# A change to a kernel

A Trainium2 kernel in raw Bass for eight cores. Each change is traced through the code before it is run; then its result is given, and at the end why.

## The inputs

From the reference program:

~~~python
D_MODEL = 1024
BATCH = 8
SEQ = 2048
DEPTH = 2
DEC_BATCH = 128
DEC_SEQ = 1
PAST_LEN = 16384
N_EVEN = (DEPTH + 1) // 2
N_ODD = DEPTH // 2
EPS = 1e-6
MEM_LEN = 256
X_HEADS = 4
X_HEAD_DIM = D_MODEL // X_HEADS
D_A = D_MODEL // 2
CONV_A_W = 31
D_B = D_MODEL // 2
POOL_WINDOWS = (2, 4, 8, 16)
MAX_POOL = 16
POOL_GROUP_DIM = D_B // len(POOL_WINDOWS)
D_C = D_MODEL // 2
C_HEADS = 4
C_HEAD_DIM = D_C // C_HEADS
CHUNK = 128
D_D = D_MODEL // 2
CONV_D_W = 3
D_FF = ((8 * D_MODEL + 3 * 256 - 1) // (3 * 256)) * 256
def setup_inputs(seed: int = 0) -> dict:
    key = jax.random.key(seed)
    ks = iter(jax.random.split(key, 40))
    f_in_even = 2 * D_A + D_B
    f_in_odd = 2 * D_C + 3 * D_D
    return {
        'x_prompt': _nrm(next(ks), (BATCH, SEQ, D_MODEL), 1.0),
        'x_sample': _nrm(next(ks), (DEC_BATCH, DEC_SEQ, D_MODEL), 1.0),
        'mem_prompt': _nrm(next(ks), (BATCH, MEM_LEN, D_MODEL), 1.0),
        'state_convA': _nrm(next(ks), (N_EVEN, DEC_BATCH, CONV_A_W - 1, D_A), 0.5),
        'state_poolB': _nrm(next(ks), (N_EVEN, DEC_BATCH, MAX_POOL - 1, D_B), 1.0),
        'state_convD': _nrm(next(ks), (N_ODD, DEC_BATCH, CONV_D_W - 1, D_D), 0.5),
        'cache_mem_k': _nrm(next(ks), (DEPTH, DEC_BATCH, MEM_LEN, X_HEADS, X_HEAD_DIM), 1.0),
        'cache_mem_v': _nrm(next(ks), (DEPTH, DEC_BATCH, MEM_LEN, X_HEADS, X_HEAD_DIM), 1.0),
        'norm_mix': 1.0 + _nrm(next(ks), (DEPTH, D_MODEL), 0.01),
        'norm_x': 1.0 + _nrm(next(ks), (DEPTH, D_MODEL), 0.01),
        'norm_ffn': 1.0 + _nrm(next(ks), (DEPTH, D_MODEL), 0.01),
        'norm_final': 1.0 + _nrm(next(ks), (D_MODEL,), 0.01),
        'w_in_even': _nrm(next(ks), (N_EVEN, D_MODEL, f_in_even), D_MODEL ** -0.5),
        'conv_a_w': _nrm(next(ks), (N_EVEN, CONV_A_W, D_A), CONV_A_W ** -0.5),
        'conv_a_b': _nrm(next(ks), (N_EVEN, D_A), 0.01),
        'ln_a_g': 1.0 + _nrm(next(ks), (N_EVEN, D_A), 0.01),
        'ln_a_b': _nrm(next(ks), (N_EVEN, D_A), 0.01),
        'pool_b_w': _nrm(next(ks), (N_EVEN, len(POOL_WINDOWS), POOL_GROUP_DIM, POOL_GROUP_DIM), POOL_GROUP_DIM ** -0.5),
        'pool_b_scale': 1.0 + _nrm(next(ks), (N_EVEN, D_B), 0.1),
        'w_out_even': _nrm(next(ks), (N_EVEN, D_A + D_B, D_MODEL), (D_A + D_B) ** -0.5),
        'w_in_odd': _nrm(next(ks), (N_ODD, D_MODEL, f_in_odd), D_MODEL ** -0.5),
        'ln_c_g': 1.0 + _nrm(next(ks), (N_ODD, D_C), 0.01),
        'ln_c_b': _nrm(next(ks), (N_ODD, D_C), 0.01),
        'ws_c': _nrm(next(ks), (N_ODD, C_HEADS, CHUNK, CHUNK), CHUNK ** -0.5),
        'bs_c': 1.0 + _nrm(next(ks), (N_ODD, C_HEADS, CHUNK), 0.01),
        'conv_d_w': _nrm(next(ks), (N_ODD, CONV_D_W, D_D), CONV_D_W ** -0.5),
        'w_out_odd': _nrm(next(ks), (N_ODD, D_C + D_D, D_MODEL), (D_C + D_D) ** -0.5),
        'wq_x': _nrm(next(ks), (DEPTH, D_MODEL, D_MODEL), D_MODEL ** -0.5),
        'wk_x': _nrm(next(ks), (DEPTH, D_MODEL, D_MODEL), D_MODEL ** -0.5),
        'wv_x': _nrm(next(ks), (DEPTH, D_MODEL, D_MODEL), D_MODEL ** -0.5),
        'wo_x': _nrm(next(ks), (DEPTH, D_MODEL, D_MODEL), D_MODEL ** -0.5),
        'w_gate': _nrm(next(ks), (DEPTH, D_MODEL, D_FF), D_MODEL ** -0.5),
        'w_up': _nrm(next(ks), (DEPTH, D_MODEL, D_FF), D_MODEL ** -0.5),
        'w_down': _nrm(next(ks), (DEPTH, D_FF, D_MODEL), D_FF ** -0.5),
    }
~~~

## The kernel

This version passes the check below. Parts that the changes do not touch are left out, as marked.

~~~python
import numpy as np
import concourse.bass as bass
import concourse.mybir as mybir
from concourse.bass_utils import run_bass_kernel_spmd
from contextlib import ExitStack
F32 = mybir.dt.float32
BF16 = mybir.dt.bfloat16
I32 = mybir.dt.int32
ALU = mybir.AluOpType
AF = mybir.ActivationFunctionType
AX = mybir.AxisListType
NCORE = 8
D = 1024
SEQ = 2048
NS = 16
DFF = 2816
EPS = 1e-6
S = "s"
# ... lines 19 to 24 left out
def g_first(g):
    return FFN[g][0][0]
def g_len(g):
    return sum(n for _, n in FFN[g])
KVH = [(0, 0, 0), (0, 0, 1), (0, 1, 0), (0, 1, 1), (1, 0, 0), (1, 0, 1), (1, 1, 0), (1, 1, 1)]
KVBUF = (0, 1, 2, 0, 1, 2, 2, 2)
SEMS = [
    "d_r1", "d_w4", "d_mem", "d_wsf", "d_bs", "d_w00", "d_poolw", "d_hista", "d_histb", "d_histd", "d_xs0", "d_xs1", "d_xsmp",
    "d_win", "d_wout", "d_kvw0", "d_kvw1", "d_kvw2", "d_stg0", "d_stg1", "d_kre", "d_vre", "d_z4", "d_wq", "d_wo",
    "d_kv0", "d_kv1", "d_kv2", "d_gu0", "d_gu1", "d_dn0", "d_dn1", "d_oc", "d_od0", "d_od1", "d_wodd", "d_gc",
# ... lines 35 to 45 stand in the diff
    def __init__(self):
        self.value = {}
        self.bank_of = {}
        self.before = {}
        self.after = {}
        self.sem = {}
        self.start()
    def start(self):
        self.n = dict.fromkeys(SEMS, 0)
        self.turn = 0
        self.held = set()
        self.last = [None] * 8
    def tick(self, kind, key, by=1, frees=None):
        self.n[kind] += by
        self.value[kind, key] = self.n[kind]
        if frees is not None:
            self.after.setdefault(frees, {})[kind] = self.n[kind]
        return self.sem.get(kind), by
    def land(self, kind, key):
        return self.tick(kind, key, 16)
    def bank(self, key, hold=False):
        while self.turn % 8 in self.held:
            self.turn += 1
        b = self.turn % 8
        self.turn += 1
        if hold:
            self.held.add(b)
        self.bank_of[key] = b
        self.before[key] = self.last[b]
        self.last[b] = key
        return b
    def drop(self, key):
        self.held.discard(self.bank_of[key])
    def freed(self, key):
        return list(self.after.get(self.before[key], {}).items())
class Engine:
# ... lines 82 to 85 left out
    def wait_ge(self, kind, key):
        self.wait_value(kind, self.t.value[kind, key] if self.e.real else self.t.value.get((kind, key), 1))
    def wait_value(self, kind, v):
        if self.seen.get(kind, 0) < v:
            self.seen[kind] = v
            self.e.wait_ge(self.t.sem.get(kind), v)
    def bank(self, key, hold=False):
        b = self.t.bank(key, hold)
        for kind, v in self.t.freed(key):
            self.wait_value(kind, v)
        return b
class Dry:
    real = False
    def then_inc(self, sem, by):
        return self
    def wait_ge(self, sem, v):
        return self
# ... lines 103 to 105 left out
    memset = affine_select = iota = reciprocal = tensor_reduce = bn_stats = bn_aggr = dma_start = op
# ... lines 107 to 121 left out
def build_program():
    nc = bass.Bass("TRN2", target_bir_lowering=False)
    def din(name, shape):
        return nc.dram_tensor(name, list(shape), F32, kind="ExternalInput").ap()
    def dout(name, shape):
        return nc.dram_tensor(name, list(shape), F32, kind="ExternalOutput").ap()
    x_p = din("x_p", [SEQ, D]); x_s = din("x_s", [NS, D]); mem = din("mem", [256, D])
    st_a = din("st_a", [NS, 30, 512]); st_b = din("st_b", [NS, 15, 512]); st_d = din("st_d", [NS, 2, 512])
    ck = din("ck", [2, NS, 256, D]); cv = din("cv", [2, NS, 256, D])
# ... lines 131 to 144 left out
    with ExitStack() as es:
        T = Table()
# ... lines 147 to 154 left out
        ident_f = sbt("ident_f", [128, 128], F32)
        ident_b = sbt("ident_b", [128, 128], BF16)
# ... lines 157 to 163 left out
        bsH = sbt("bsH", [1, 512], BF16)
# ... lines 165 to 177 left out
        qS = sbt("qS", [128, 8, NS], BF16)
# ... lines 179 to 191 left out
        W = sbt("W", [128, WW], F32)
        pb = [es.enter_context(nc.psum_tensor("pb%d" % i, [128, 512], F32)) for i in range(8)]
        def av(region, off, shape, dt):
            n = 1
            for s in shape[1:]:
                n *= s
            words = n if dt in (F32, I32) else (n + 1) // 2
            w0 = off // 4
            ap = region[0:shape[0], w0:w0 + words]
            if dt != F32:
                ap = ap.bitcast(dt)
            if len(shape) >= 3:
                names = "abcdef"[:len(shape) - 1]
                kw = {names[i]: shape[i + 1] for i in range(1, len(names))}
                ap = ap.rearrange("p (%s) -> p %s" % (" ".join(names), " ".join(names)), **kw)
            return ap
        def bf(b):
            return pb[b][:, :].bitcast(BF16)
        def bk(key):
            return pb[T.bank_of[key]]
# ... lines 212 to 217 left out
        Wout_e = av(slots, 24576, [128, 8, D], BF16)
# ... lines 219 to 236 left out
        memf = av(hA, S3, [128, 2, D], F32)
# ... lines 238 to 243 left out
        R2 = av(W, 20992, [128, 128], F32)
        wsf = av(W, 21504, [128, 4, 128], F32)
        bsF = av(W, 23552, [1, 512], F32)
        ii = av(W, 25600, [128, 16], I32)
        mask32 = av(W, 25664, [128, 32], F32)
        m32b = av(W, 25792, [128, 32], F32)
        Wq = av(slots, 0, [128, 8, D], BF16)
        PT = av(slots, 16384, [128, 8, 512], BF16)
        oT = av(slots, 24576, [128, 8, 512], BF16)
        Wo = av(slots, 32768, [128, 8, D], BF16)
# ... lines 254 to 267 stand in the diff
        dn = [av(slots, 24576 + 12288 * i, [128, 6, D], BF16) for i in range(2)]
        WC = av(slots, 0, [128, 8, D], BF16)
        gC = av(slots, 16384, [128, 512], F32)
        bC = av(slots, 18432, [128, 512], F32)
        WD = [av(slots, 24576 + 12288 * i, [128, 8, 3, 256], BF16) for i in range(2)]
        Wout_o = av(hA, S3, [128, 8, D], BF16)
        u_sb = av(W, 6144, [128, 4, 512], F32)
        vt = [av(W, 14336 + 2048 * i, [128, 512], F32) for i in range(2)]
        vb = av(W, 18432, [128, 4, 512], BF16)
        yTo = av(W, 22528, [128, 8, 512], BF16)
        gd = av(W, 30720, [128, 4, 514], F32)
        toko = [av(W, 38944 + 2048 * i, [128, 512], F32) for i in range(2)]
        ys = [av(W, 35008 + 4096 * i, [128, D], F32) for i in range(2)]
# ... lines 281 to 284 left out
        def x_ready(n, t):
            if n == "mix0":
                return "a_x", t
            o = {"x0": "m0", "ffn0": "a0", "x1": "m1", "ffn1": "a1"}.get(n)
# ... lines 289 to 291 left out
        def h_free(n, t):
# ... lines 293 to 295 left out
            if n[0] == "x":
                if t >= 2:
                    return "m_q", (l, t - 2, 7)
                return ("m_even", (t + 2, 3, "z")) if l == 0 else ("m_odd", (t + 2, 3, "b"))
            if n[:3] == "ffn":
                return ("m_q", (l, t + 2, 7)) if t < 2 else None
            if n == "mix1":
                return ("m_u", (0, 21, t)) if t < 2 else ("m_odd", (t - 2, 3, "b"))
            return "m_u", (1, 21, t)
        def sp_prog(p):
            e = p.e
            def rows(r0, src, n):
                e.dma_start(out=R1[r0:r0 + n, :], in_=src.rearrange("(c p) -> c p", p=128)).then_inc(*T.land("d_r1", r0))
# ... lines 309 to 354 left out
            p.wait_ge("m_u", (0, len(UNITS) - 1, S))
# ... lines 356 to 360 left out
            p.wait_ge("v_vt", (3, 3))
            e.dma_start(out=o_pc[:, :], in_=vt[1]).then_inc(*T.land("d_ov0", 0))
            p.wait_ge("a_tok", "pd")
# ... lines 364 to 390 left out
        def sp_stg(p, h):
            l, i, hf = KVH[h]
            for mc in range(2):
                p.wait_ge("a_stg", (h, mc))
                p.e.dma_start(out=(o_pk, o_pv)[i][l, mc * 128:(mc + 1) * 128, hf * 512:(hf + 1) * 512], in_=stg[mc]).then_inc(*T.land("d_stg%d" % mc, (h, mc)))
        def sp_y(p, t):
            e = p.e
            if t == S:
                p.wait_ge("a_y", (S, 0, 1))
                e.dma_start(out=y_s[:, :], in_=ys[1][0:NS, :]).then_inc(*T.land("d_oy1", S))
                return
            for s in range(4):
                p.wait_ge("a_y", (t, s, 1))
                e.dma_start(out=y_p[t * 512 + s * 128:t * 512 + (s + 1) * 128, :], in_=ys[s % 2]).then_inc(*T.land("d_oy%d" % (s % 2), (t, s)))
        def pool_prog(p):
            e = p.e
            def select(ap, pattern, mult, base, op):
                e.affine_select(out=ap, in_=ap, pattern=pattern, compare_op=op, fill=0.0, base=base,
                                channel_multiplier=mult).then_inc(*T.tick("p_const", "s%d" % T.n["p_const"]))
# ... lines 410 to 438 left out
            pool_w(p, Wout_e, w_out_even[0], 0, 1024, "d_wout", 0)
# ... lines 440 to 443 left out
            pool_w(p, Wq, wq_x[0], 0, 1024, "d_wq", 0)
# ... lines 445 to 447 left out
            p.wait_ge("m_d", (0, 2, S))
            pool_wd(p, 0)
            p.wait_ge("m_u", (0, len(UNITS) - 1, S))
            pool_w(p, WC, w_in_odd[0], 0, 1024, "d_oc", 0)
            pool_w(p, Wout_o, w_out_odd[0], 0, 1024, "d_wodd", 0)
            p.wait_ge("m_d", (0, 3, 3, 7))
            pool_wd(p, 1)
            pool_kre(p, 1)
            p.wait_ge("m_oddu", (3, 3))
            pool_w(p, Wq, wq_x[1], 0, 1024, "d_wq", 1)
            pool_attn(p, 1)
            pool_ffn(p, 1)
        def pool_w(p, dst, src, lo, hi, kind, key):
            src = src.rearrange("(k p) f -> p k f", p=128)
            for k0 in range(0, 8, 2):
                p.e.dma_start(out=dst[:, k0:k0 + 2, :], in_=src[:, k0:k0 + 2, lo:hi]).then_inc(*T.land(kind, key))
        def pool_kvw(p, h):
# ... lines 465 to 469 left out
            src = (wk_x, wv_x)[i][l].rearrange("(k p) f -> p k f", p=128)
            p.e.dma_start(out=kvw[b], in_=src[:, :, hf * 512:(hf + 1) * 512]).then_inc(*T.land("d_kvw%d" % b, h))
        def pool_wd(p, i):
            src = w_in_odd[0].rearrange("(k p) f -> p k f", p=128)
            for k in range(3):
                lo = 1024 + k * 512 + i * 256
                p.e.dma_start(out=WD[i][:, :, k, :], in_=src[:, :, lo:lo + 256]).then_inc(*T.land("d_od%d" % i, k))
        def pool_kre(p, l):
            e = p.e
            last = 3 if l == 0 else 7
            for mc in range(2):
                p.wait_ge("d_stg%d" % mc, (last, mc))
            if l == 0:
                p.wait_ge("m_x", (3, 3, 1))
            else:
                p.wait_ge("m_o", (0, 3, 7))
            e.dma_start(out=Vp[:], in_=o_pk[l].rearrange("(c p) f -> p c f", p=128)).then_inc(*T.land("d_kre", l))
            p.wait_ge("m_kt", l)
# ... lines 488 to 509 stand in the diff
                pool_cache(p, l, "v", n)
            p.wait_ge("m_o", (l, 3, 7))
            pool_gu(p, l, 1)
            for n in (7, 8):
                pool_cache(p, l, "v", n)
            p.wait_ge("m_out", ("a%d" % l, 3, 7))
            pool_dn(p, l, 0)
            for n in range(9, NS):
                pool_cache(p, l, "v", n)
        def pool_gu(p, l, u):
            g, f, n = UNITS[u]
            if u == 0:
                p.wait_ge("m_q", (l, 3, 7))
            if u >= 2:
                p.wait_ge("m_u", (l, u - 2, S))
            for j, w in enumerate((w_gate, w_up)):
                src = w[l].rearrange("(k p) f -> p k f", p=128)
                p.e.dma_start(out=gu[u % 2][j][:, :, 0:n * 128], in_=src[:, :, f * 128:(f + n) * 128]).then_inc(*T.land("d_gu%d" % (u % 2), (l, u, j)))
        def pool_dn(p, l, g):
            f, n = g_first(g), g_len(g)
            if g == 1:
                p.wait_ge("m_out", ("a%d" % l, S))
            elif g:
                p.wait_ge("m_d", (l, g - 2, S))
# ... lines 534 to 546 left out
        def pe_prog(p):
# ... lines 548 to 552 left out
            b = p.bank("prm")
            e.transpose(out=pb[b][:, 0:128], in_=R1, identity=ident_f[:]).then_inc(*T.tick("m_prm", "prm"))
            pe_rms(p, "mix0", 0)
            p.wait_ge("d_w4", 7)
            b = p.bank("w4")
            e.transpose(out=pb[b][:, 0:128], in_=R2, identity=ident_f[:]).then_inc(*T.tick("m_prm", "w4"))
            p.wait_ge("d_xsmp", 0)
            b = p.bank(("x", S))
            for kc in range(8):
                i = e.transpose(out=pb[b][:, kc * NS:(kc + 1) * NS], in_=xs_s()[:, kc * 128:(kc + 1) * 128], identity=ident_f[0:NS, 0:NS])
# ... lines 563 to 565 left out
            for kc in range(8):
                b = p.bank(("mem", kc))
                for mc in range(2):
                    i = e.transpose(out=pb[b][:, mc * 128:(mc + 1) * 128], in_=memf[:, mc, kc * 128:(kc + 1) * 128], identity=ident_f[:])
                i.then_inc(*T.tick("m_mem", kc))
            p.wait_ge("p_wsf", 0)
            for h in range(4):
                b = p.bank(("ws", h))
                e.transpose(out=pb[b][:, 0:128], in_=wsf[:, h, :], identity=ident_f[:]).then_inc(*T.tick("m_prm", ("ws", h)))
# ... lines 575 to 713 left out
        def pe_conv(p, t):
# ... lines 715 to 717 left out
            for c in range(4):
                b = p.bank(("conv", t, c))
                for q in range(8):
                    for j in range(4):
                        i = p.e.matmul(pb[b][32 * j:32 * j + 32, :], lhsT=CW[:, q * 16 + 4 * c + j, :], rhs=Z4[:, c, j, 4 * q:4 * q + 512], start=q == 0, stop=q == 7,
                                       tile_position=(0, 32 * j))
# ... lines 724 to 746 left out
        def pe_out(p, n, w, src, t, part=(0, 8)):
# ... lines 748 to 778 left out
        def pe_q(p, l, t, lo, hi):
            if lo == 0:
                p.wait_ge("v_h", ("x%d" % l, t))
            for fc in range(lo, hi):
                proj(p, ("q", l, t, fc), lambda kc: Wq[:, kc, fc * 128:(fc + 1) * 128], hT[t % 2]).then_inc(*T.tick("m_q", (l, t, fc)))
        def pe_attn(p, l, mixer_out, ln_last):
            e = p.e
            sample = pe_attn_sample(p, l)
            def scores(t, s):
                tk = slice(s * 128, (s + 1) * 128)
                p.wait_ge("a_q", (l, t, 7))
                p.wait_ge("a_kt", l)
                b = [p.bank(("s", l, t, s, i), hold=True) for i in range(2)]
                for h in range(4):
                    i = group(p, pb[b[h // 2]][:, (h % 2) * 256:(h % 2) * 256 + 256], [(qT[:, 2 * h + dc, tk], KT[:, 2 * h + dc, :]) for dc in range(2)])
                    if h % 2:
                        i.then_inc(*T.tick("m_s", (l, t, s, h // 2)))
            def transposed(t, s):
                for i in range(2):
                    T.drop(("s", l, t, s, i))
                p.wait_ge("v_pn", (l, t, s))
# ... lines 800 to 804 left out
                i.then_inc(*T.tick("m_pt", (l, t, s)))
            def filler(t, part):
                if part < 2:
# ... lines 808 to 810 left out
                    else:
                        if t == 1 and part == 0:
                            p.wait_ge("d_wo", l)
                        pe_out(p, "a%d" % l, Wo, oT, t - 1, r)
                elif t < 3:
# ... lines 816 to 823 left out
            proj_sample(p, ("qs", l), [lambda kc, f0=f0: Wq[:, kc, f0:f0 + 128] for f0 in range(0, 1024, 128)]).then_inc(*T.tick("m_q", (l, S)))
            for t in PT4:
                scores(t, 0)
                scores(t, 1)
# ... lines 828 to 830 left out
                scores(t, 2)
# ... lines 832 to 838 left out
                scores(t, 3)
# ... lines 840 to 849 left out
                p.wait_ge("a_pt", (l, t, 3))
                if t == 0:
                    p.wait_ge("d_vre", l)
                for e_ in range(8):
                    b = p.bank(("o", l, t, e_))
                    group(p, pb[b][:, :], [(Vp[:, mc, e_ * 128:(e_ + 1) * 128], PT[:, 2 * (e_ // 2) + mc, :]) for mc in range(2)]).then_inc(*T.tick("m_o", (l, t, e_)))
# ... lines 856 to 858 left out
            pe_out(p, "a%d" % l, Wo, oT, 3)
# ... lines 860 to 866 left out
            for _ in sample:
                pass
            pe_out_sample(p, "a%d" % l, Wo, oS)
            pe_down(p, l, 0, 0)
            pe_rms(p, "ffn%d" % l, S)
            pe_down(p, l, 0, 1)
            for u in range(2):
                pe_gu_sample(p, l, u)
            for t in (2, 3, S):
# ... lines 876 to 914 stand in the diff
                    T.drop(("so", l))
                yield
            p.wait_ge("a_sot", l)
            b = p.bank(("sot", l))
            for kc in range(8):
                i = e.transpose(out=bf(b)[:, kc * NS:(kc + 1) * NS], in_=q_tm[:, kc * 128:(kc + 1) * 128], identity=ident_b[0:NS, 0:NS])
            i.then_inc(*T.tick("m_sot", l))
            yield
        def unit_of(f):
            return [u for u, (g, f0, n) in enumerate(UNITS) if f0 <= f < f0 + n][0]
        def pe_gu(p, l, f, t):
# ... lines 926 to 929 left out
            for j, kind in enumerate("gu"):
                proj(p, (kind, l, f, t), lambda kc: gu[u % 2][j][:, kc, q * 128:(q + 1) * 128], hT[t]).then_inc(*T.tick("m_" + kind, (l, f, t)))
        def pe_gu_sample(p, l, u):
            n = UNITS[u][2]
            p.wait_ge("v_h", ("ffn%d" % l, S))
            proj_sample(p, ("gus", l, u), [lambda kc, j=j, q=q: gu[u % 2][j][:, kc, q * 128:(q + 1) * 128] for j in range(2) for q in range(n)]).then_inc(
                *T.tick("m_u", (l, u, S)))
        def pe_down(p, l, g, t):
            n = g_len(g)
            p.wait_ge("d_dn%d" % (g % 2), (l, g))
            p.wait_ge("v_act", (l, g_first(g) + n - 1, t))
            if t == S:
                b = p.bank(("ds", l, g))
                for oc in range(8):
                    i = group(p, pb[b][:, oc * NS:(oc + 1) * NS], [(dn[g % 2][:, j, oc * 128:(oc + 1) * 128], actS[:, j, :]) for j in range(n)])
                i.then_inc(*T.tick("m_d", (l, g, S)))
                return
            for oc in range(8):
                b = p.bank(("d", l, g, t, oc))
                group(p, pb[b][:, :], [(dn[g % 2][:, j, oc * 128:(oc + 1) * 128], act[:, j, t, :]) for j in range(n)]).then_inc(*T.tick("m_d", (l, g, t, oc)))
# ... lines 950 to 980 left out
        def pe_y(p, t):
            e = p.e
            p.wait_ge("v_h", ("fin", t))
            if t == S:
                for kq in range(2):
# ... lines 986 to 988 left out
                    i.then_inc(*T.tick("m_y", (S, 0, kq)))
                return
            for s in range(4):
                for kq in range(2):
# ... lines 993 to 995 left out
                    i.then_inc(*T.tick("m_y", (t, s, kq)))
        def pe_uv_sample(p):
            p.wait_ge("v_h", ("mix1", S))
            proj_sample(p, "uvs", [lambda kc, f0=f0: WC[:, kc, f0:f0 + 128] for f0 in range(0, 1024, 128)]).then_inc(*T.tick("m_oddu", S))
        def pe_v(p, t):
            h = hT[t % 2]
            p.wait_ge("v_h", ("mix1", t))
            for s in range(4):
                b = p.bank(("v", t, s))
                group(p, pb[b][:, :], [(h[:, kc, s * 128:(s + 1) * 128], WC[:, kc, 512:1024]) for kc in range(8)]).then_inc(*T.tick("m_v", (t, s)))
        def pe_u(p, t):
            for c in range(4):
                proj(p, ("u", "o", t, c), lambda kc: WC[:, kc, c * 128:(c + 1) * 128], hT[t % 2]).then_inc(*T.tick("m_oddu", (t, c)))
# ... lines 1009 to 1166 left out
        def act_conv(p, t):
            e = p.e
            for c in range(4):
# ... lines 1170 to 1174 left out
                bias = prm[:, C_AB + c:C_AB + c + 1]
# ... lines 1176 to 1201 left out
        def act_ln_sample(p, n, src, dst, func, gcol_, bcol, after):
# ... lines 1203 to 1209 left out
            e.activation(out=mS[1][:], in_=b[:, 0:NS], func=AF.Copy).then_inc(*T.tick("a_lnt", (n, S, "mu"), frees=("lns", n)))
            p.wait_ge("v_lnt", (n, S))
            e.activation(out=mS[0][:], in_=mS[0][:], func=AF.Ln, bias=eps_t[:, 0:1], scale=1.0).then_inc(*T.tick("a_lnt", (n, S, "ln")))
            p.wait_ge("a_lnt", (n, S, "ln"))
            e.activation(out=mS[0][:], in_=mS[0][:], func=AF.Exp, scale=-0.5).then_inc(*T.tick("a_lnt", (n, S, "rs")))
            p.wait_ge("v_lny", (n, S))
            for c in range(4):
                e.activation(out=dst(c), in_=src[:, c, :], func=func, scale=prm[:, gcol_ + c:gcol_ + c + 1], bias=prm[:, bcol + c:bcol + c + 1]).then_inc(
                    *T.tick("a_lny", (n, S, c)))
        def act_tok(p, key, stage, nrow, after=None):
            p.wait_ge("m_tok", key)
            if after is not None:
                p.wait_ge(*after)
            p.e.activation(out=stage[0:nrow, :], in_=bk(("tok", key))[0:nrow, :], func=AF.Copy).then_inc(*T.tick("a_tok", key, frees=("tok", key)))
        def act_q(p, l, t, lo, hi):
            for fc in range(lo, hi):
                p.wait_ge("m_q", (l, t, fc))
                if l and t == 0 and fc == 0:
                    p.wait_ge("v_yg", (3, 3))
                p.e.activation(out=qT[:, fc, :], in_=bk(("q", l, t, fc))[:, :], func=AF.Identity, scale=0.0625).then_inc(*T.tick("a_q", (l, t, fc), frees=("q", l, t, fc)))
        def act_attn(p, l, ln_last):
            e = p.e
            sample = act_attn_sample(p, l)
            def probs(t, s):
                r = s % 2
                p.wait_ge("v_max", (l, t, s))
                if s >= 2 or t:
                    p.wait_ge("v_pn", (l, t, s - 2) if s >= 2 else (l, t - 1, s + 2))
# ... lines 1238 to 1242 left out
                for h in range(4):
                    e.activation(out=Pun[r][:, h, :], in_=bk(("s", l, t, s, h // 2))[:, (h % 2) * 256:(h % 2) * 256 + 256], func=AF.Exp,
                                 bias=sm2[r][:, h:h + 1], scale=1.0, accum_out=sm2[r][:, 4 + h:5 + h]).then_inc(*T.tick("a_p", (l, t, s, h), frees=("s", l, t, s, h // 2)))
            def transposed(t, s):
                p.wait_ge("m_pt", (l, t, s))
                e.activation(out=PT[:, :, s * 128:(s + 1) * 128], in_=bf(T.bank_of["pt", l, t, s]).rearrange("p (a t) -> p a t", t=128), func=AF.Copy).then_inc(
                    *T.tick("a_pt", (l, t, s), frees=("pt", l, t, s)))
# ... lines 1250 to 1257 left out
            p.wait_ge("m_q", (l, S))
            e.activation(out=qS[:], in_=bk(("qs", l))[:, 0:8 * NS].rearrange("p (a t) -> p a t", t=NS), func=AF.Identity, scale=0.0625).then_inc(
                *T.tick("a_q", (l, S), frees=("qs", l)))
            ln_last()
            for t in PT4:
# ... lines 1263 to 1286 left out
                for e_ in range(8):
                    p.wait_ge("m_o", (l, t, e_))
                    e.activation(out=oT[:, e_, :], in_=bk(("o", l, t, e_))[:, :], func=AF.Copy).then_inc(*T.tick("a_o", (l, t, e_), frees=("o", l, t, e_)))
# ... lines 1290 to 1295 left out
            act_rstd(p, "ffn%d" % l, 3)
            next(sample, None)
            for f, t in ((1, 2), (2, 0), (2, 1), (0, 3), (2, 2), (1, 3), (2, 3), (3, 0), (3, 1), (3, 2), (3, 3)):
                act_silu(p, l, f, t)
                next(sample, None)
            for _ in sample:
                pass
            act_sq(p, "ffn%d" % l, S)
            act_rstd(p, "ffn%d" % l, S)
            for u in range(2):
# ... lines 1306 to 1322 stand in the diff
            p.wait_ge("m_so", (l, NS - 1))
            for h in range(4):
                e.activation(out=q_tm[:, h * 256:(h + 1) * 256], in_=bk(("so", l))[32 * h:32 * h + 16, 0:256], func=AF.Copy).then_inc(*T.tick("a_sot", l, frees=("so", l)))
            p.wait_ge("m_sot", l)
            e.activation(out=oS[:], in_=bf(T.bank_of["sot", l])[:, 0:8 * NS].rearrange("p (a t) -> p a t", t=NS), func=AF.Copy).then_inc(*T.tick("a_o", (l, S), frees=("sot", l)))
            yield
        def silu_buf(p):
            i = p.silus
            p.silus += 1
            return av(hA, 24576 + 2048 * (i % 2), [128, 512], F32) if i < 4 else sg[i % 2]
        def act_silu(p, l, f, t):
# ... lines 1334 to 1336 left out
            if len(p.before) >= 2:
                p.wait_ge("v_act", p.before[-2])
            p.wait_ge("m_g", (l, f, t))
            p.e.activation(out=silu_buf(p), in_=bk(("g", l, f, t))[:, :], func=AF.Silu).then_inc(*T.tick("a_silu", (l, f, t), frees=("g", l, f, t)))
            p.before.append((l, f, t))
        def act_silu_sample(p, l, u):
            n = UNITS[u][2]
            p.wait_ge("m_u", (l, u, S))
            if u:
                p.wait_ge("v_act", (l, u - 1, "us"))
            p.e.activation(out=sgS[:, 0:n, :], in_=bk(("gus", l, u))[:, 0:n * NS].rearrange("p (c t) -> p c t", t=NS), func=AF.Silu).then_inc(*T.tick("a_silu", (l, u, S)))
# ... lines 1348 to 1374 left out
        def act_y(p, t):
            for s in range(4 if t != S else 1):
                n = 128 if t != S else NS
                dst = ys[s % 2] if t != S else ys[1]
                for kq in range(2):
                    p.wait_ge("m_y", (t, s, kq))
                    if kq == 0 and t != S:
                        if s >= 2 or t:
                            p.wait_ge("d_oy%d" % (s % 2), (t, s - 2) if s >= 2 else (t - 1, s + 2))
                        elif s == 1:
                            p.wait_ge("d_oy1", S)
                    p.e.activation(out=dst[0:n, kq * 512:(kq + 1) * 512], in_=bk(("y", t, s, kq))[0:n, :], func=AF.Copy).then_inc(
                        *T.tick("a_y", (t, s, kq), frees=("y", t, s, kq)))
        def act_uv_sample(p):
            b = bk("uvs")
            p.wait_ge("m_oddu", S)
            p.e.activation(out=aS[0][:], in_=b[:, 0:64].rearrange("p (c t) -> p c t", t=NS), func=AF.Copy).then_inc(*T.tick("a_vs", "u"))
            p.e.activation(out=aS[1][:], in_=b[:, 64:128].rearrange("p (c t) -> p c t", t=NS), func=AF.Copy).then_inc(*T.tick("a_vs", "v", frees="uvs"))
        def act_v(p, t):
            for s in range(4):
                m = smv[s % 2]
                p.wait_ge("v_vst", (t, s))
                p.e.activation(out=m[:, 10:11], in_=m[:, 9:10], func=AF.Ln, bias=eps_t[:, 0:1], scale=1.0).then_inc(*T.tick("a_vr", (t, s, "ln")))
                p.wait_ge("a_vr", (t, s, "ln"))
                p.e.activation(out=m[:, 10:11], in_=m[:, 10:11], func=AF.Exp, scale=-0.5).then_inc(*T.tick("a_vr", (t, s)))
        def act_u(p, t):
            for c in range(4):
                p.wait_ge("m_oddu", (t, c))
                if t:
                    p.wait_ge("v_yg", (t - 1, c))
                p.e.activation(out=u_sb[:, c, :], in_=bk(("u", "o", t, c))[:, :], func=AF.Copy).then_inc(*T.tick("a_u", (t, c), frees=("u", "o", t, c)))
        def act_chb(p, t):
            for c in range(4):
                p.wait_ge("m_odd", (t, c, "c"))
                if c or t:
                    p.wait_ge("v_gd", (t, c - 1) if c else (t - 1, 3))
                p.e.activation(out=tmp0, in_=bk(("od", t, c, "c"))[:, :], func=AF.Copy).then_inc(*T.tick("a_gc", (t, c), frees=("od", t, c, "c")))
        def dve_prog(p):
            e = p.e
            p.wait_ge("p_const", "all")
            e.tensor_copy(out=ident_b[:], in_=ident_f[:]).then_inc(*T.tick("v_const", "id"))
            e.tensor_copy(out=invc[:], in_=ii).then_inc(*T.tick("v_const", "ii"))
            e.tensor_tensor(out=mask32, in0=ident_f[:, 0:32], in1=ident_f[:, 32:64], op=ALU.add).then_inc(*T.tick("v_const", "m1"))
# ... lines 1418 to 1551 left out
            p.e.tensor_tensor(out=tmp1, in0=bk(("lnq", t))[:, :], in1=tmp1, op=ALU.subtract).then_inc(*T.tick("v_lnt", t, frees=("lnq", t)))
# ... lines 1553 to 1596 left out
        def dve_ln_sample(p, n, src):
# ... lines 1598 to 1600 left out
            e.tensor_tensor(out=src[:], in0=src[:], in1=mS[1][:].unsqueeze(1).to_broadcast([128, 4, NS]), op=ALU.subtract).then_inc(*T.tick("v_lnt", (n, S, "c")))
            p.wait_ge("v_lnt", (n, S, "c"))
            p.wait_ge("a_lnt", (n, S, "rs"))
            e.tensor_tensor(out=src[:], in0=src[:], in1=mS[0][:].unsqueeze(1).to_broadcast([128, 4, NS]), op=ALU.mult).then_inc(*T.tick("v_lny", (n, S)))
        def dve_pool_sample(p):
            e = p.e
            p.wait_ge("m_ln", ("a", S))
# ... lines 1608 to 1613 left out
        def dve_attn(p, l):
# ... lines 1615 to 1617 left out
            def maxes(t, s):
                r = s % 2
                for i in range(2):
                    p.wait_ge("m_s", (l, t, s, i))
                    inst = e.tensor_reduce(out=sm2[r][:, 2 * i:2 * i + 2], in_=bk(("s", l, t, s, i))[:, :].rearrange("p (h m) -> p h m", m=256),
                                           axis=AX.X, op=ALU.max, negate=True)
                inst.then_inc(*T.tick("v_max", (l, t, s)))
            def norm(t, s):
                r = s % 2
                p.wait_ge("a_p", (l, t, s, 3))
                e.reciprocal(out=sm2[r][:, 8:12], in_=sm2[r][:, 4:8]).then_inc(*T.tick("v_rec", (l, t, s)))
                p.wait_ge("v_rec", (l, t, s))
                if s >= 2 or t:
                    p.wait_ge("m_pt", (l, t, s - 2) if s >= 2 else (l, t - 1, s + 2))
                for h in range(4):
                    inst = e.tensor_scalar(out=Pn[r][:, h, :], in0=Pun[r][:, h, :], scalar1=sm2[r][:, 8 + h:9 + h], scalar2=None, op0=ALU.mult)
                inst.then_inc(*T.tick("v_pn", (l, t, s)))
            def filler(t, part):
                if part < 2:
                    dve_out(p, *((out, 3) if t == 0 else ("a%d" % l, t - 1)), part=(4 * part, 4 * part + 4))
                elif t == 3:
# ... lines 1639 to 1679 left out
            dve_h(p, "ffn%d" % l, S)
            dve_down(p, l, 0, 1)
            for u in range(2):
                dve_act_sample(p, l, u)
            for t in (2, 3, S):
                dve_down(p, l, 0, t)
        def dve_attn_sample(p, l):
            e = p.e
            if l == 0:
                p.wait_ge("v_lny", (3, 3))
# ... lines 1690 to 1724 stand in the diff
                p.silus = 0
            p.wait_ge("a_silu", (l, f, t))
            p.wait_ge("m_u", (l, f, t))
            g = UNITS[unit_of(f)][0]
            p.e.tensor_tensor(out=act[:, f - g_first(g), t, :], in0=silu_buf(p), in1=bk(("u", l, f, t))[:, :], op=ALU.mult).then_inc(
                *T.tick("v_act", (l, f, t), frees=("u", l, f, t)))
        def dve_act_sample(p, l, u):
            g, f0, n = UNITS[u]
            j = f0 - g_first(g)
            p.wait_ge("a_silu", (l, u, S))
            if g and j == 0:
                p.wait_ge("m_d", (l, g - 1, S))
            p.e.tensor_tensor(out=actS[:, j:j + n, :], in0=sgS[:, 0:n, :], in1=bk(("gus", l, u))[:, n * NS:2 * n * NS].rearrange("p (c t) -> p c t", t=NS), op=ALU.mult).then_inc(
                *T.tick("v_act", (l, u, "us"), frees=("gus", l, u)))
            T.value["v_act", (l, f0 + n - 1, S)] = T.value["v_act", (l, u, "us")]
        def dve_down(p, l, g, t):
            if t == S:
                p.wait_ge("m_d", (l, g, S))
# ... lines 1743 to 1745 left out
            for oc in range(8):
                p.wait_ge("m_d", (l, g, t, oc))
# ... lines 1748 to 1774 left out
        def dve_v(p, t):
            e = p.e
            def stats(s):
                m = smv[s % 2]
                p.wait_ge("m_v", (t, s))
                e.bn_stats(out=m[:, 0:6], in_=bk(("v", t, s))[:, :]).then_inc(*T.tick("v_vn", (t, s, "st")))
                p.wait_ge("v_vn", (t, s, "st"))
                e.bn_aggr(out=m[:, 8:10], in_=m[:, 0:6]).then_inc(*T.tick("v_vst", (t, s)))
            def scaled(s):
                m, v = smv[s % 2], vt[s % 2]
                p.wait_ge("a_vr", (t, s))
                e.tensor_scalar(out=v, in0=bk(("v", t, s))[:, :], scalar1=m[:, 8:9], scalar2=m[:, 10:11], op0=ALU.subtract, op1=ALU.mult).then_inc(
                    *T.tick("v_vn", (t, s, "n"), frees=("v", t, s)))
                p.wait_ge("v_vn", (t, s, "n"))
                e.tensor_tensor(out=v, in0=v, in1=gC, op=ALU.mult).then_inc(*T.tick("v_vn", (t, s, "g")))
                p.wait_ge("v_vn", (t, s, "g"))
                e.tensor_tensor(out=v, in0=v, in1=bC, op=ALU.add).then_inc(*T.tick("v_vt", (t, s)))
                p.wait_ge("v_vt", (t, s))
                e.tensor_copy(out=vb[:, s, :], in_=v).then_inc(*T.tick("v_vb", (t, s)))
            stats(0)
            for s in range(4):
                if s < 3:
                    if s:
                        p.wait_ge("v_vb", (t, s - 1))
                    stats(s + 1)
                scaled(s)
        def dve_chb(p, t):
            e = p.e
            if t:
                p.wait_ge("v_dy", (t - 1, "h"))
            e.tensor_copy(out=gd[:, :, 0:2], in_=gdH[:]).then_inc(*T.tick("v_dc", (t, "in")))
            p.wait_ge("v_dc", (t, "in"))
            for c in range(4):
                p.wait_ge("a_gc", (t, c))
                p.wait_ge("m_odd", (t, c, "h"))
                e.tensor_tensor(out=gd[:, c, 2:514], in0=tmp0, in1=bk(("od", t, c, "h"))[:, :], op=ALU.mult).then_inc(*T.tick("v_gd", (t, c), frees=("od", t, c, "h")))
                p.wait_ge("v_gd", (t, c))
                e.tensor_scalar(out=tmp1, in0=gd[:, c, 0:512], scalar1=prm[:, C_DW + c:C_DW + c + 1], scalar2=None, op0=ALU.mult).then_inc(*T.tick("v_dc", (t, c, 0)))
                for k in (1, 2):
                    p.wait_ge("v_dc", (t, c, k - 1))
                    e.scalar_tensor_tensor(out=tmp1, in0=gd[:, c, k:k + 512], scalar=prm[:, C_DW + 4 * k + c:C_DW + 4 * k + c + 1], in1=tmp1, op0=ALU.mult, op1=ALU.add).then_inc(
                        *T.tick("v_dc", (t, c, k)))
                p.wait_ge("v_dc", (t, c, 2))
                p.wait_ge("m_odd", (t, c, "b"))
                e.tensor_tensor(out=yTo[:, 4 + c, :], in0=tmp1, in1=bk(("od", t, c, "b"))[:, :], op=ALU.mult).then_inc(*T.tick("v_dy", (t, c), frees=("od", t, c, "b")))
                p.wait_ge("v_dy", (t, c))
            if t < 3:
                e.tensor_copy(out=gdH[:], in_=gd[:, :, 512:514]).then_inc(*T.tick("v_dy", (t, "h")))
# ... lines 1823 to 1826 left out
            e.tensor_tensor(out=aS[2][:], in0=aS[3][:], in1=b[:, 64:128].rearrange("p (c t) -> p c t", t=NS), op=ALU.mult).then_inc(*T.tick("v_gd", S))
# ... lines 1828 to 1832 left out
            e.tensor_tensor(out=yS[:, 4:8, :], in0=tS[:, 4:8, :], in1=b[:, 128:192].rearrange("p (c t) -> p c t", t=NS), op=ALU.mult).then_inc(*T.tick("v_dy", "sd", frees="chbs"))
            dve_ln_sample(p, "c", aS[1])
            p.wait_ge("a_lny", ("c", S, 3))
            e.tensor_tensor(out=tS[:, 0:4, :], in0=aS[1][:], in1=ws00[:].unsqueeze(2).to_broadcast([128, 4, NS]), op=ALU.mult).then_inc(*T.tick("v_sg", 0))
            p.wait_ge("v_sg", 0)
            e.tensor_tensor(out=tS[:, 0:4, :], in0=tS[:, 0:4, :], in1=bs0[:].unsqueeze(2).to_broadcast([128, 4, NS]), op=ALU.add).then_inc(*T.tick("v_sg", 1))
            p.wait_ge("v_sg", 1)
            e.tensor_tensor(out=yS[:, 0:4, :], in0=aS[0][:], in1=tS[:, 0:4, :], op=ALU.mult).then_inc(*T.tick("v_dy", S))
# ... lines 1841 to 1845 left out
        T.sem = {k: es.enter_context(nc.semaphore(k)) for k in SEMS}
# ... lines 1847 to 1906 left out
~~~

## The check

Each version is built for the chip and then run in the instruction-level simulator with its race detector on. The run must end, and the outputs must be finite and agree with the reference within bounds. A version can fail by a data race, a semaphore race, a deadlock, NaN or inf, wrong values, a read of memory that it has not written, or a refusal by the build. The simulator fills memory that was never written with NaN and refuses most reads of bytes that still belong to an earlier tile.

## Change 1, to the kernel above

~~~diff
--- before.py
+++ after.py
@@ -35,11 +35,11 @@
     "d_otok0", "d_otok1", "d_ov0", "d_oy0", "d_oy1", "d_odd",
     "p_const", "p_raw", "p_wsf",
     "m_prm", "m_mem", "m_hist", "m_kv", "m_x", "m_rms", "m_even", "m_conv", "m_ln", "m_pool", "m_out", "m_tok", "m_kt",
-    "m_q", "m_s", "m_pt", "m_o", "m_sq", "m_qb", "m_ss", "m_sp", "m_so", "m_sot", "m_g", "m_u", "m_d", "m_oddu", "m_v", "m_gate", "m_odd", "m_y",
+    "m_q", "m_s", "m_pt", "m_o", "m_skt", "m_ss", "m_sp", "m_so", "m_sot", "m_g", "m_u", "m_d", "m_oddu", "m_v", "m_gate", "m_odd", "m_y",
     "a_mem", "a_stg", "a_x", "a_sq", "a_ln", "a_rstd", "a_sig", "a_zb", "a_ca", "a_cab", "a_csq", "a_lnt", "a_lny", "a_pooly", "a_tok", "a_kt",
-    "a_q", "a_p", "a_pt", "a_o", "a_qtm", "a_sexp", "a_spt", "a_sot", "a_silu", "a_u", "a_vr", "a_vs", "a_gc", "a_y",
+    "a_q", "a_p", "a_pt", "a_o", "a_skt", "a_sexp", "a_sot", "a_silu", "a_u", "a_vr", "a_vs", "a_gc", "a_y",
     "v_const", "v_prm", "v_hist", "v_h", "v_ht", "v_add", "v_zh", "v_za", "v_sconv", "v_lnt", "v_lny", "v_pool", "v_pooled", "v_zbh",
-    "v_max", "v_rec", "v_pn", "v_sdot", "v_smax", "v_srec", "v_spn", "v_pm", "v_act", "v_vst", "v_vn", "v_vt", "v_vb", "v_yg", "v_sg", "v_gd",
+    "v_max", "v_rec", "v_pn", "v_qm", "v_skt", "v_smax", "v_srec", "v_spn", "v_pm", "v_act", "v_vst", "v_vn", "v_vt", "v_vb", "v_yg", "v_sg", "v_gd",
     "v_dc", "v_dy", "v_yf",
 ]
 class Table:
@@ -254,14 +254,14 @@
         Pn = [av(W, 2048 * i, [128, 4, 256], BF16) for i in range(2)]
         qT = av(W, 6144, [128, 8, 512], BF16)
         Pun = [av(W, 14336 + 4096 * i, [128, 4, 256], F32) for i in range(2)]
-        KV = [av(W, o, [128, 2, D], BF16) for o in (22656, 26752, 30912)]
-        q_tm = av(W, 35008, [NS, D], BF16)
-        Pm = av(W, 37056, [128, 2, 4, 256], BF16)
-        junk = av(W, 41152, [128, 256], F32)
-        STs = av(W, 42176, [128, 2, NS, 4], F32)
-        S_sm = av(W, 42688, [64, 256], F32)
-        PTs = av(W, 43712, [128, 2, NS, 4], F32)
-        sms = av(W, 44224, [128, 16], F32)
+        KV = [av(W, o, [128, 2, D], BF16) for o in (30720, 34816, 22528)]
+        KTs = av(W, 22528, [128, 8, 256], BF16)
+        q_tm = av(W, 26624, [NS, D], BF16)
+        S_sm = av(W, 28672, [128, 256], F32)
+        Pm = av(W, 38976, [128, 2, 4, 256], BF16)
+        qm = av(W, 38976, [128, 8, 256], BF16)
+        zrow = av(W, 43072, [1, 128], BF16)
+        sms = av(W, 43328, [128, 16], F32)
         sg = [av(W, 2048 * i, [128, 512], F32) for i in range(2)]
         act = av(W, 6144, [128, 6, 4, 512], BF16)
         gu = [[av(slots, 12288 * i + 6144 * j, [128, 8, 384], BF16) for j in range(2)] for i in range(2)]
@@ -488,22 +488,34 @@
             e.dma_start(out=Vp[:], in_=o_pv[l].rearrange("(c p) f -> p c f", p=128)).then_inc(*T.land("d_vre", l))
         def pool_cache(p, layer, kind, n):
             if kind == "k":
-                if n >= 3:
-                    p.wait_ge("v_sdot", (layer, n - 3))
-                src = ck
+                if n >= 2:
+                    p.wait_ge("m_skt", (layer, n - 2))
+                src, r = ck, n % 2
             else:
-                p.wait_ge("m_so", (layer, n - 3)) if n >= 3 else p.wait_ge("v_sdot", (layer, 13 + n))
-                src = cv
-            r = n % 3 if kind == "k" else (n + 1) % 3
+                if n < 2:
+                    p.wait_ge("m_skt", (layer, 14 + n))
+                elif n == 2:
+                    p.wait_ge("m_ss", (layer, NS - 1))
+                else:
+                    p.wait_ge("m_so", (layer, n - 3))
+                src, r = cv, n % 3
             p.e.dma_start(out=KV[r], in_=src[layer, n].rearrange("(c p) f -> p c f", p=128)).then_inc(*T.land("d_kv%d" % r, (kind, layer, n)))
         def pool_attn(p, l):
             if l == 0:
-                p.wait_ge("m_pool", (3, 3))
-                for n in range(3):
+                p.wait_ge("m_tok", "pb")
+                pool_cache(p, l, "k", 0)
+                p.wait_ge("m_ln", (3, "lnq"))
+                pool_cache(p, l, "k", 1)
+                p.wait_ge("m_out", ("m0", 3, 7))
+                pool_w(p, Wo, wo_x[l], 0, 1024, "d_wo", l)
+            else:
+                p.wait_ge("m_odd", (3, 3, "b"))
+                pool_w(p, Wo, wo_x[l], 0, 1024, "d_wo", l)
+                p.wait_ge("v_dy", (3, 3))
+                p.wait_ge("m_tok", "pd")
+                for n in range(2):
                     pool_cache(p, l, "k", n)
-            p.wait_ge("m_out", ("m%d" % l, 3, 7))
-            pool_w(p, Wo, wo_x[l], 0, 1024, "d_wo", l)
-            for n in range(3 if l == 0 else 0, NS):
+            for n in range(2, NS):
                 pool_cache(p, l, "k", n)
             pool_gu(p, l, 0)
             for n in range(7):
@@ -876,39 +888,46 @@
                 pe_down(p, l, 0, t)
         def pe_attn_sample(p, l):
             e = p.e
-            p.wait_ge("a_q", (l, S))
-            b = p.bank(("sq", l))
-            for fc in range(8):
-                i = e.transpose(out=bf(b)[0:NS, fc * 128:(fc + 1) * 128], in_=qS[:, fc, :], identity=ident_b[:])
-            i.then_inc(*T.tick("m_sq", l))
+            p.wait_ge("v_qm", l)
+            bs = p.bank(("ss", l), hold=True)
+            e.matmul(pb[bs][:, 0:256], lhsT=zrow, rhs=bsH[0:1, 0:256], start=True, stop=False)
             yield
-            p.wait_ge("a_qtm", l)
+            def scores(n):
+                p.wait_ge("a_skt", (l, n))
+                p.wait_ge("v_skt", (l, n))
+                for dc in range(2):
+                    for h in range(4):
+                        i = e.matmul(pb[bs][32 * h:32 * h + 16, 0:256], lhsT=qm[:, 2 * h + dc, n * NS:(n + 1) * NS], rhs=KTs[:, 2 * h + dc, :],
+                                     start=False, stop=n == NS - 1 and dc == 1, tile_position=(0, 32 * h))
+                i.then_inc(*T.tick("m_ss", (l, n)))
             for n in range(NS):
-                for i in range(2):
-                    b = p.bank(("qb", l, n, i))
-                    e.matmul(pb[b][:, :], lhsT=ident_b[0:NS, n:n + 1].to_broadcast([NS, 128]), rhs=q_tm[:, i * 512:(i + 1) * 512], start=True, stop=True).then_inc(
-                        *T.tick("m_qb", (l, n, i)))
-                if n != 7:
-                    yield
-            p.wait_ge("v_sdot", (l, NS - 1))
-            b = p.bank(("ss", l))
-            for mc in range(2):
-                i = e.transpose(out=pb[b][0:64, mc * 128:(mc + 1) * 128], in_=STs[:, mc, :, :].rearrange("p n h -> p (n h)"), identity=ident_f[:])
-            i.then_inc(*T.tick("m_ss", l))
+                if n:
+                    scores(n - 1)
+                p.wait_ge("d_kv%d" % (n % 2), ("k", l, n))
+                for mc in range(2):
+                    b = p.bank(("skt", l, n, mc))
+                    for ec in range(8):
+                        i = e.transpose(out=bf(b)[:, ec * 128:(ec + 1) * 128], in_=KV[n % 2][:, mc, ec * 128:(ec + 1) * 128], identity=ident_b[:])
+                    i.then_inc(*T.tick("m_skt", (l, n, mc)))
+                T.tick("m_skt", (l, n), 0)
+                yield
+            scores(NS - 1)
             yield
             p.wait_ge("v_spn", l)
-            b = p.bank(("sp", l))
+            T.drop(("ss", l))
+            b = p.bank(("sp", l), hold=True)
             for mc in range(2):
-                i = e.transpose(out=pb[b][:, mc * 64:(mc + 1) * 64], in_=S_sm[:, mc * 128:(mc + 1) * 128], identity=ident_f[0:64, 0:64])
+                i = e.transpose(out=pb[b][:, mc * 128:(mc + 1) * 128], in_=S_sm[:, mc * 128:(mc + 1) * 128], identity=ident_f[:])
             i.then_inc(*T.tick("m_sp", l))
             yield
             bo = p.bank(("so", l), hold=True)
+            T.drop(("sp", l))
             for n in range(NS):
                 p.wait_ge("v_pm", l)
-                p.wait_ge("d_kv%d" % ((n + 1) % 3), ("v", l, n))
+                p.wait_ge("d_kv%d" % (n % 3), ("v", l, n))
                 for mc in range(2):
                     for h in range(4):
-                        i = e.matmul(pb[bo][32 * h:32 * h + 16, 0:256], lhsT=Pm[:, mc, h, n * NS:(n + 1) * NS], rhs=KV[(n + 1) % 3][:, mc, h * 256:(h + 1) * 256],
+                        i = e.matmul(pb[bo][32 * h:32 * h + 16, 0:256], lhsT=Pm[:, mc, h, n * NS:(n + 1) * NS], rhs=KV[n % 3][:, mc, h * 256:(h + 1) * 256],
                                      start=n == 0 and mc == 0, stop=n == NS - 1 and mc == 1, tile_position=(0, 32 * h))
                 i.then_inc(*T.tick("m_so", (l, n)))
                 if n == NS - 1:
@@ -1306,17 +1325,18 @@
                 act_silu_sample(p, l, u)
         def act_attn_sample(p, l):
             e = p.e
-            p.wait_ge("m_sq", l)
-            e.activation(out=q_tm, in_=bf(T.bank_of["sq", l])[0:NS, :], func=AF.Copy).then_inc(*T.tick("a_qtm", l, frees=("sq", l)))
             yield
-            for n in range(NS - 1):
+            for n in range(NS):
+                if n:
+                    p.wait_ge("m_ss", (l, n - 1))
+                p.wait_ge("m_skt", (l, n, 0))
+                e.activation(out=KTs[:, :, 0:128], in_=bf(T.bank_of["skt", l, n, 0]).rearrange("p (a t) -> p a t", t=128), func=AF.Copy).then_inc(
+                    *T.tick("a_skt", (l, n), frees=("skt", l, n, 0)))
                 yield
+            yield
             p.wait_ge("v_smax", l)
-            e.activation(out=S_sm, in_=bk(("ss", l))[0:64, 0:256], func=AF.Exp, bias=sms[0:64, 0:1], scale=1.0, accum_out=sms[0:64, 4:5]).then_inc(
+            e.activation(out=S_sm, in_=bk(("ss", l))[:, 0:256], func=AF.Exp, bias=sms[:, 0:1], scale=1.0, accum_out=sms[:, 4:5]).then_inc(
                 *T.tick("a_sexp", l, frees=("ss", l)))
-            yield
-            p.wait_ge("m_sp", l)
-            e.activation(out=PTs.rearrange("p c n h -> p (c n h)"), in_=bk(("sp", l))[:, 0:128], func=AF.Copy).then_inc(*T.tick("a_spt", l, frees=("sp", l)))
             yield
             for n in range(NS):
                 yield
@@ -1690,35 +1710,34 @@
             else:
                 p.wait_ge("d_otok0", "pd")
                 p.wait_ge("d_otok1", "sd")
+            e.memset(zrow, 0.0)
             e.memset(Pm, 0.0).then_inc(*T.tick("v_pm", (l, 0)))
+            p.wait_ge("v_pm", (l, 0))
+            p.wait_ge("a_q", (l, S))
+            e.tensor_copy(out=qm[:, :, 0:256:17], in_=qS[:]).then_inc(*T.tick("v_qm", l))
             yield
             for n in range(NS):
-                p.wait_ge("d_kv%d" % (n % 3), ("k", l, n))
-                p.wait_ge("m_qb", (l, n, 1))
-                for mc in range(2):
-                    for h in range(4):
-                        frees = ("qb", l, n, h // 2) if mc == 1 and h % 2 else None
-                        i = e.scalar_tensor_tensor(out=junk, in0=KV[n % 3][:, mc, h * 256:(h + 1) * 256], scalar=1.0,
-                                                   in1=bk(("qb", l, n, h // 2))[:, (h % 2) * 256:(h % 2) * 256 + 256], op0=ALU.mult, op1=ALU.mult,
-                                                   accum_out=STs[:, mc, n, h:h + 1])
-                        i.then_inc(*T.tick("v_sdot", (l, n), frees=frees))
-                        p.wait_ge("v_sdot", (l, n))
-                if n != 7:
-                    yield
-            p.wait_ge("m_ss", l)
-            e.tensor_reduce(out=sms[0:64, 0:1], in_=bk(("ss", l))[0:64, 0:256], axis=AX.X, op=ALU.max, negate=True).then_inc(*T.tick("v_smax", l))
+                if n:
+                    p.wait_ge("m_ss", (l, n - 1))
+                p.wait_ge("m_skt", (l, n, 1))
+                e.tensor_copy(out=KTs[:, :, 128:256], in_=bf(T.bank_of["skt", l, n, 1]).rearrange("p (a t) -> p a t", t=128)).then_inc(
+                    *T.tick("v_skt", (l, n), frees=("skt", l, n, 1)))
+                yield
+            yield
+            p.wait_ge("m_ss", (l, NS - 1))
+            e.tensor_reduce(out=sms[:, 0:1], in_=bk(("ss", l))[:, 0:256], axis=AX.X, op=ALU.max, negate=True).then_inc(*T.tick("v_smax", l))
             p.wait_ge("a_sexp", l)
-            e.reciprocal(out=sms[0:64, 8:9], in_=sms[0:64, 4:5]).then_inc(*T.tick("v_srec", l))
+            e.reciprocal(out=sms[:, 8:9], in_=sms[:, 4:5]).then_inc(*T.tick("v_srec", l))
             p.wait_ge("v_srec", l)
-            e.tensor_scalar(out=S_sm, in0=S_sm, scalar1=sms[0:64, 8:9], scalar2=None, op0=ALU.mult).then_inc(*T.tick("v_spn", l))
+            e.tensor_scalar(out=S_sm, in0=S_sm, scalar1=sms[:, 8:9], scalar2=None, op0=ALU.mult).then_inc(*T.tick("v_spn", l))
             yield
-            p.wait_ge("a_spt", l)
-            p.wait_ge("v_pm", (l, 0))
+            p.wait_ge("m_sp", l)
             for mc in range(2):
-                i = e.tensor_copy(out=Pm[:, mc, :, 0:256:17], in_=PTs[:, mc, :, :].rearrange("p n h -> p h n"))
-            i.then_inc(*T.tick("v_pm", l))
+                src = bk(("sp", l))[:, mc * 128:(mc + 1) * 128].rearrange("p (h n) -> p h n", n=32)
+                i = e.tensor_copy(out=Pm[:, mc, :, 0:256:17], in_=src[:, :, 0:NS])
+            i.then_inc(*T.tick("v_pm", l, frees=("sp", l)))
             yield
-            for n in range(NS + 1):
+            for n in range(NS):
                 yield
         def dve_act(p, l, f, t):
             if (f, t) == (0, 0):
~~~

### Trace

1. The hunks in order.
- SEMS: drops `m_sq`, `m_qb`, `a_qtm`, `a_spt`, `v_sdot`; adds `m_skt`, `a_skt`, `v_skt`, `v_qm`.
- Views: moves KV, `q_tm`, `S_sm`, `Pm`, `sms` in W; adds `KTs`, `qm`, `zrow`; drops `junk`, `STs`, `PTs`.
- `pool_cache`, `pool_attn`: two K buffers, three V buffers, new release waits, Wo moved.
- `pe_attn_sample`: K transposed on TensorE; scores accumulate in held bank "ss"; "sp" is held.
- `act_attn_sample`, `dve_attn_sample`: each evacuates half of K^T; softmax on 128 rows; Pm written directly from PSUM.

2. Byte ranges per partition.
- KV[0] is 30720..34816, KV[1] 34816..38912, KV[2] 22528..26624.
- KTs is 22528..26624, the same bytes as KV[2].
- q_tm is 26624..28672, S_sm 28672..29696, Pm and qm 38976..43072, zrow 43072..43328, sms 43328..43392.
- Pun ends at 14336+8192 = 22528, so it is clear. The old map reached 44288, so W is large enough.

3. Does the KTs/KV[2] alias break? K uses only `n % 2`, buffers 0 and 1. The first V load into KV[2] is n=2, and it waits `m_ss (l, 15)`. TensorE has then read KTs for every sample. V 0 waits `m_skt (l,14)` and V 1 waits `m_skt (l,15)`, the last readers of KV[0] and KV[1]. V 3 waits `m_so (l,0)`. K 2 waits `m_skt (l,0)`. Each `d_kv` semaphore therefore has one load in flight, with its predecessor already waited on by the consumer.

4. Is the qm/Pm alias clean? `e.memset(Pm, 0.0)` clears all 2048 elements, and DVE waits `v_pm (l,0)` before writing `qm[:, :, 0:256:17]`, 16 positions in each of 8 blocks. Pm later writes the same positions of its eight (mc, h) blocks, so no q value survives. That write waits `m_sp`, which follows every score matmul in TensorE's order. MATMULs complete in program order, as the Trainium skill's TensorE page says.

5. Score arithmetic. The lhsT block `n*NS:(n+1)*NS` has one nonzero column: element 17n is column n. Sample n adds only to row 32h+n. Trips n=0, 7 and 15 use elements 0, 119 and 255. KTs block 2h+dc holds features h*256+dc*128 onward, matching qS.

6. Does accumulation start from known bits? The zero matmul has `start=True`, K=1, M=128, N=256, so all four quadrants have bits set and data zero. Later matmuls use `start=False` and add, which is the rule on the Trainium skill's PSUM page. No other group enters this bank while it is held. Rows 16..31 of each quadrant are 0, so exp gives 1 and the sum is 256: finite. `bsH` is multiplied by zero; it must be finite and written, and its writer is left out. zrow's memset precedes `v_qm` on DVE, and PE waits on that.

7. Are KTs halves overwritten too soon? ACT at n waits `m_ss (l,n-1)` and `m_skt (l,n,0)`; DVE likewise for half 1. PE's `scores(n)` waits both `a_skt` and `v_skt`. For n=0 no score precedes. For n=15, scores run in the extra segment. `T.tick("m_skt", (l, n), 0)` only names the current count, equal to that of half 1.

8. PSUM shapes. Each skt bank takes 8×128 bf16 = 2048 bytes, a whole bank. Half 0 is freed by `a_skt`, half 1 by `v_skt`. "ss" is freed by `a_sexp`, after `v_smax`; DVE's max read precedes it. "sp" holds 256 fp32 columns; column 32h+n maps to `src[:, h, n]`, giving [128,4,16], and is freed by `v_pm`. "sp" remains held until "so" has chosen another bank.

9. Overlap with FFN: act is 6144..30720, with block j at 6144+4096j. KTs equals j=4; q_tm and S_sm lie in j=5. The interleaved silu trips use f=0..3, ending at 22528. Later blocks are written after `m_u` from matmuls queued behind the sample's.

10. Layer 1: KV[0] and KV[1] lie in gd (30720..38944). The pool waits `v_dy (3,3)` and `m_tok "pd"`, covering the DVE and PE readers. Pm overlaps toko, closed by `d_otok0` and `d_otok1`. Wo at 32768..49152 overlaps WD; `m_odd (3,3,"b")` covers the prompt's last use. The place of the sample's WD matmuls is left out.

11. Layer 1: KTs overlaps yTo (22528..30720), read by the mixer output of t=3. The old pool order waited `m_out`. Now ACT's write waits only on `m_skt (1,0,0)`, so PE must issue that transpose behind the mixer output. `filler(t, part)` shows that output in parts 0 and 1 of t=0; the `next(sample)` calls are left out. A first segment after part 0 and a second after part 1 would be safe. This remains open.

12. Can the waits cycle? Segments: scores(15) is PE segment 18; max and exp are segment 19 on DVE and ACT; PE segment 19 waits `v_spn`, and PE segment 20 waits `v_pm` from DVE segment 20. Slack falls from one segment to none. ACT's silu loop calls `next` after its work, so a matching PE order leaves DVE and ACT nothing blocked behind PE.

13. Pool cycle: for l=0, K 2 is issued after `m_out ("m0",3,7)`, and PE now waits for it in segment 4. K 15 waits `m_skt (l,13)`, PE segment 15, before gu 0 is loaded; the old wait was satisfied in DVE segment 13. PE must make those calls before its first gate matmul. The call sites are left out, so no cycle is shown.

14. Layer 0: KV[0] and KV[1] wait `m_tok "pb"` and `m_ln (3,"lnq")`; the even views are left out. DVE's `a_q (l,S)` wait precedes qm, and ACT issues that before `ln_last()`, so no visible cycle there.

15. Weighing. Printed arithmetic, aliases, bank frees and buffer counts all close. The riskiest new access is the KTs write over V/K buffer bytes, closed by `p.wait_ge("m_ss", (layer, NS - 1))`. Remaining risk is a deadlock or race from unprinted segment placement (steps 11 to 13). The forecast is a pass, with moderate confidence.

Verdict before the run: it passes the check (chance of passing: 62 in 100).

### Result

The version passed the check. It also gave the right result on a Trainium2 chip.

## Why change 1 passed

A near version deadlocked:

~~~text
DeadlockException: Deadlock detected!
simulate(): machine quiescent with 5 timeline(s) still parked — deadlock:
  Core 0: PE waits for ACT, ACT waits for DVE, DVE waits for PE.
  Core 0: PE is stuck at I-3691 (EventSemaphore, just before kernel.py:557): a_sexp (Sem197) is 0 and must be >= 1. ACT I-14464 (Activation, kernel.py:1337) would add 1, but comes 1 instruction after I-14463, where ACT is stuck; 1 more instruction would add to it.
[cut]
~~~

From that version to this one:

~~~diff
--- before.py
+++ after.py
@@ -913,8 +913,8 @@
                 yield
             scores(NS - 1)
-            T.drop(("ss", l))
             yield
             p.wait_ge("v_spn", l)
-            b = p.bank(("sp", l))
+            T.drop(("ss", l))
+            b = p.bank(("sp", l), hold=True)
             for mc in range(2):
                 i = e.transpose(out=pb[b][:, mc * 128:(mc + 1) * 128], in_=S_sm[:, mc * 128:(mc + 1) * 128], identity=ident_f[:])
@@ -922,4 +922,5 @@
             yield
             bo = p.bank(("so", l), hold=True)
+            T.drop(("sp", l))
             for n in range(NS):
                 p.wait_ge("v_pm", l)
~~~

`bank` makes the next taker of a PSUM bank wait for its previous holder's release: "ss" is released by `a_sexp`, "sp" by `v_pm`. PE therefore must not hand either bank to interleaved work before that release can happen.

The near version ran `T.drop(("ss", l))` right after `scores(NS - 1)`, before the `yield`. PE's work in that gap could rotate onto the "ss" bank. The message shows PE stuck on `a_sexp`, 0 where 1 is needed, with ACT I-14464 one instruction behind I-14463. The blocked ACT step is likely `p.wait_ge("v_smax", l)`. DVE in turn waits for PE; which DVE wait that is, the cut message does not name.

Here the drop follows `p.wait_ge("v_spn", l)`. DVE reaches `v_spn` only after `a_sexp` and `v_srec`, so a later taker's release wait is already met.

`b = p.bank(("sp", l), hold=True)` applies the same rule across the next `yield`: interleaved work cannot be made to wait on `v_pm` early. After `bo` is chosen, `T.drop(("sp", l))` runs, and PE waits `v_pm` before taking another bank. A version with only the "sp" part missing was not run.

The rule comes from the code (`bank`, `freed`) and the message.

The trace in hindsight. Step 15 misnames one access: its `m_ss` wait holds back the load of V 2 over the KTs bytes, as step 3 says, and not the KTs write. The forecast rested mainly on steps 3, 7 and 8. Step 8 named both releases and saw that "sp" stays held until "so" has its bank. It never asked what happens if "ss" is dropped before `a_sexp`. Step 12 counted segments correctly, but did not consider a release wait placed in front of PE's interleaved work, the near version's actual cycle; so the main risk was closed only in part. Steps 9 and 11 to 14 leaned on left-out call sites. The pass settles, for the simulator, the doubts left open in steps 11 to 13 about the KTs write and the waits; the chip run gave the right result.

To carry over. When a change keeps a rotating PSUM bank live across interleaved work, check that the bank stays held until the issuing engine has waited on something that follows its release, or that the rotation does not hand the bank to interleaved work before that release can happen.
